# A change to a kernel

A Trainium2 kernel in Tile. Each change is traced through the code before it is run; then its result is given, and at the end why.

## The inputs

From the reference program:

~~~python
D_MODEL = 1024
BATCH = 1
SEQ = 512
DEPTH = 1
HEAD_DIM = 64
D_MIX = D_MODEL
N_HEADS_A = (D_MIX // 2) // HEAD_DIM
N_KV_A = 2
N_HEADS_B = (D_MIX // 2) // HEAD_DIM
DILATED_CONFIGS = ((128, 1), (512, 4), (2048, 16))
Q_BLOCK = 128
GRID_W = 64
ROPE_THETA = 10000.0
D_FF = 2816
EPS = 1e-6
NEG_INF = -1e30
A_Q = N_HEADS_A * HEAD_DIM
A_KV = N_KV_A * HEAD_DIM
B_QKV = N_HEADS_B * HEAD_DIM
QKV_COLS = A_Q + 2 * A_KV + 3 * B_QKV
QKV_SPLITS = (A_Q, A_Q + A_KV, A_Q + 2 * A_KV, A_Q + 2 * A_KV + B_QKV, A_Q + 2 * A_KV + 2 * B_QKV)
DEPTH_2 = 2
A_HEADS = 4
A_QK_DIM = 64
A_V_DIM = 2 * A_QK_DIM
A_QK_COLS = A_HEADS * 2 * A_QK_DIM
A_WIDTH = A_HEADS * A_V_DIM
ROPE_THETA_2 = 500000.0
ROPE_DIM = A_QK_DIM // 4
NEG_INF_2 = -1e30
C_WIDTH = 512
CONV_WIDTH = 3
R_HEADS = 4
R_QK_DIM = 64
R_V_DIM = 2 * R_QK_DIM
R_QK_COLS = R_HEADS * R_QK_DIM
R_WIDTH = R_HEADS * R_V_DIM
R_CHUNK = 128
RET_THETA = 10000.0
N_BRANCH = 3
BRANCH_WIDTH = 512
IN_COLS = sum(SPLIT_SIZES)
def setup_inputs(seed=0):
    out = dict(first_inputs(seed))
    for name, value in second_inputs(seed + 1).items():
        if name != "x":
            out[name + "_2"] = value
    return out
def setup_inputs(seed=0):
    import zlib
    import numpy as np
    out = dict(_drawn_inputs(seed))
    spreads = {}
    factors = {'ffn1_post_g': 3.504,
     'mix_post_g': 3.168,
     'q_norm_g': 6.005,
     'k_norm_g': 5.891,
     'ffn2_pre_g': 5.113,
     'ffn2_post_g': 6.965,
     'norm_g_2': 6.168,
     'attn_lambda_2': 2.84,
     'attn_subln_g_2': 200.0,
     'final_norm_g_2': 158.902}
    for name, (base, spread) in spreads.items():
        noise = np.random.default_rng([zlib.crc32(name.encode()), seed]).standard_normal(out[name].shape)
        drawn = base * np.exp(spread * noise) if base else spread * noise
        out[name] = __import__('jax').numpy.asarray(drawn.astype(out[name].dtype))
    for name, factor in factors.items():
        out[name] = (out[name] * factor).astype(out[name].dtype)
    return out
~~~

## The kernel

This version passes the check below. Parts that the changes do not touch are left out, as marked.

~~~python
import math
from collections import deque
from contextlib import ExitStack
import numpy as np
import concourse.bass as bass
import concourse.tile as tile
from concourse import mybir
from concourse.masks import make_identity
from concourse._compat import with_exitstack
F32 = mybir.dt.float32
F32R = mybir.dt.float32r
AF = mybir.ActivationFunctionType
ALU = mybir.AluOpType
AX = mybir.AxisListType
P = 128
T = 512
NT = T // P
D = 1024
KT = D // P
D_FF = 2816
FT = D_FF // P
EPS = 1e-6
LANES = {"a": 1, "r": 2}
BEHIND = {"a": 4000.0, "r": 2000.0}
SLACK = 0.0
POOL = 1
EAGER = 1000.0
STEPS = {"a": 2, "r": 3}
N_SLOTS = 71
N_PIECES = 2672
UNIT = 8
RAW_BUFS = 4
HL_BUFS = 5
FETCH_LEAD = 5
SPLIT_LEAD = 2
BIG = 1e30
VEC = {}
N_VEC = 0
# ... lines 39 to 46 left out
TABLES = ["ax_cos", "ax_sin", "rb_cos", "rb_sin", "df_cos", "df_sin", "rt_cos", "rt_sin",
          "causal", "decay0", "decay1", "decay2", "decay3"]
PERM = np.r_[0:16, 32:48, 16:32, 48:64]
class Clock:
    HOP = 110.0
    def __init__(self):
        self.t = {"pe": 0.0, "act": 0.0, "dve": 0.0, "pool": 0.0, "sp": 0.0}
        self.dma = 0.0
        self.written = {}
        self.used = {}
        self.table = None
    @staticmethod
    def span(ap):
        if ap.shape[0] == 1 or len(ap.ap) < 2:
            return 0, 1 << 30
        pitch = ap.ap[0][0]
        lo = ap.offset % pitch if pitch else 0
        return lo, lo + 1 + sum(s * (n - 1) for s, n in list(ap.ap)[1:])
    def ready(self, *aps):
        t = 0.0
        for ap in aps:
            lo, hi = self.span(ap)
            for a, b, end in self.written.get(ap.name, ()):
                if a < hi and lo < b:
                    t = max(t, end)
        return t
    def alloc(self, name, old):
        self.used[name] = self.used.get(old, 0.0)
        self.written.pop(old, None)
# ... lines 76 to 95 left out
        psum = any(str(i.space) == bass.MemoryType.PSUM for i in ins)
# ... lines 97 to 105 left out
    def note(self, eng, fn, args, kw):
# ... lines 107 to 130 left out
        end = t + self.cost(eng, fn, outs[0], ins, kw)
# ... lines 132 to 140 left out
        for o in outs:
            self.finish(o, end)
    def finish(self, out, end):
        lo, hi = self.span(out)
        w = self.written.setdefault(out.name, [])
        w[:] = [e for e in w if not (lo <= e[0] and e[1] <= hi)]
        w.append((lo, hi, end))
class Engine:
    def __init__(self, engine, name, clock):
        self._engine, self._name, self._clock = engine, name, clock
    def __getattr__(self, fn):
        f = getattr(self._engine, fn)
        if not callable(f):
            return f
        def call(*args, **kw):
            r = f(*args, **kw)
            self._clock.note(self._name, fn, args, kw)
            return r
        return call
class Engines:
    def __init__(self, nc, clock):
        self.tensor = Engine(nc.tensor, "pe", clock)
        self.vector = Engine(nc.vector, "dve", clock)
        self.scalar = Engine(nc.scalar, "act", clock)
        self.gpsimd = Engine(nc.gpsimd, "pool", clock)
        self.sync = Engine(nc.sync, "sp", clock)
class Core:
    def __init__(self, ctx, tc, wpack, xT, vecs, tables, dilated, outT):
        self.tc, self.clock = tc, Clock()
        self.nc = Engines(tc.nc, self.clock)
        self.on = {}
        self.wpack, self.xT, self.vecs_d, self.tables_d = wpack, xT, vecs, tables
        self.dilated_d, self.outT = dilated, outT
        self.wpool = ctx.enter_context(tc.tile_pool(name="weights", bufs=1))
        self.pool = ctx.enter_context(tc.tile_pool(name="slots", bufs=1))
        self.cpool = ctx.enter_context(tc.tile_pool(name="consts", bufs=1))
        self.small = ctx.enter_context(tc.tile_pool(name="small", bufs=6))
        self.psum = ctx.enter_context(tc.tile_pool(name="psum", bufs=1, space=bass.MemoryType.PSUM))
# ... lines 179 to 191 left out
        self.sb = [3, 4]
        self.si = 0
    def nm(self, s):
        self.uid += 1
        return f"{s}_{self.uid}"
    def slot(self, dtype=F32, name="s"):
        assert self.free_slots, "no slot left"
        i = self.free_slots.popleft()
        self.low = min(self.low, len(self.free_slots))
        t = self.seen(f"s{i}", self.pool.tile([P, T], dtype, tag=f"s{i}", name=self.nm(name)))
        self.slot_of[id(t)] = (i, t)
        return t
    def free(self, *ts):
        for t in ts:
            i, _ = self.slot_of.pop(id(t))
            self.free_slots.append(i)
    def cols(self, n, name="c"):
        return self.small.tile([P, n], F32, tag=f"c{n}", name=self.nm(name))
    def keep(self, n, name):
        return self.small.tile([P, n], F32, tag="keep_" + name, bufs=2, name=self.nm(name))
    def bank(self, i, name="b"):
        return self.seen(f"b{i}", self.psum.tile([P, T], F32, tag=f"b{i}", name=self.nm(name)))
    def seen(self, tag, t):
        self.clock.alloc(t.name, self.on.get(tag))
        self.on[tag] = t.name
        return t
    def gnext(self):
        self.gi += 1
        return self.gb[(self.gi - 1) % len(self.gb)]
    def gbank(self):
        return self.bank(self.gnext(), "g")
    def scores_banks(self, n):
        self.si += n
        return [self.sb[(self.si - n + i) % len(self.sb)] for i in range(n)]
    def vec(self, name, k=0, n=1):
        c = VEC[name] + k
        return self.vecs[:, c : c + n]
    def _fetch(self):
        u = self.fetched
        raw = self.seen(f"wr{u % RAW_BUFS}", self.wpool.tile([P, UNIT * P], F32, tag=f"wr{u % RAW_BUFS}", name=f"wr_{u}"))
        if u == 0:
            h = UNIT * P // 4
            for i in range(4):
                self.nc.sync.dma_start(out=raw[:, i * h : (i + 1) * h], in_=self.wpack[u][:, i * h : (i + 1) * h])
        else:
            self.nc.sync.dma_start(out=raw, in_=self.wpack[u])
        self.raw[u] = raw
        self.fetched += 1
    def split_eng(self, u):
        if u >= N_PIECES // UNIT - 3:
            return self.nc.vector
        return self.nc.gpsimd if u < self.pool_until else self.light(1200.0)
    def _split(self, eng=None):
# ... lines 245 to 247 left out
        h = self.seen(f"wh{u % HL_BUFS}", self.wpool.tile([P, UNIT * P], F32R, tag=f"wh{u % HL_BUFS}", name=f"wh_{u}"))
        l = self.seen(f"wl{u % HL_BUFS}", self.wpool.tile([P, UNIT * P], F32R, tag=f"wl{u % HL_BUFS}", name=f"wl_{u}"))
# ... lines 250 to 262 left out
        units = N_PIECES // UNIT
# ... lines 264 to 271 left out
    def add_bg(self, q, gen):
        self.queues[q].append([gen, None])
    def step(self, q, i=0):
        queue = self.queues[q]
        e = queue[i]
        try:
            e[1] = next(e[0])
        except StopIteration:
            del queue[i]
# ... lines 281 to 301 left out
    def tick(self, n=1):
        for q in ("a", "r"):
            for _ in range(n * STEPS[q]):
                i = self.can(q)
                if i is None:
                    break
                self.step(q, i)
    def drain(self, until=None):
        while (self.queues["a"] or self.queues["r"]) and not (until and until()):
# ... lines 311 to 316 left out
            if not moved:
# ... lines 318 to 321 left out
                else:
                    self.step("a")
    def mm3(self, ps, wh, wl, xh, xl, start, stop):
        mm = self.nc.tensor.matmul
        mm(ps, wh, xh, start=start, stop=False)
        mm(ps, wh, xl, start=False, stop=False)
        mm(ps, wl, xh, start=False, stop=stop)
    def gemm(self, ps, xs, descs, hooks=()):
        n = len(descs)
        for k in range(n):
            if k in hooks:
                hooks[k]()
            wh, wl = self.pieces([descs[k]])
            xh, xl = xs[k]
            self.mm3(ps, wh, wl, xh, xl, k == 0, k == n - 1)
            if k % 2 == 1:
                self.tick()
    def gemm_k_outer(self, pss, xs, desc, n, prep=None):
        for k in range(n):
            if prep is not None:
                prep(k)
            for j, ps in enumerate(pss):
                wh, wl = self.pieces([desc(j, k)])
                xh, xl = xs[k]
                self.mm3(ps, wh, wl, xh, xl, k == 0, k == n - 1)
            self.tick(2)
    def gemm_tok(self, xs, desc):
        pss = [self.gbank() for _ in range(NT)]
        n = len(xs)
        for k in range(n):
            wh, wl = self.pieces([desc(j, k) for j in range(4)])
            xh, xl = xs[k]
            for j in range(NT):
                s = slice(j * P, (j + 1) * P)
                self.mm3(pss[j], xh[:, s], xl[:, s], wh, wl, k == 0, k == n - 1)
            self.tick(2)
        return pss
    def copy(self, dst, src):
        t = self.clock.t
        if t["act"] <= t["dve"] + 120.0:
            self.nc.scalar.copy(dst, src)
        else:
            self.nc.vector.tensor_copy(dst, src)
    def scaled_col(self, ps, col, name):
        t = self.slot(F32, name)
        if self.clock.t["act"] <= self.clock.t["dve"]:
            self.nc.scalar.activation(t, ps, AF.Copy, scale=col)
        else:
            self.nc.vector.tensor_scalar(t, ps, col, None, ALU.mult)
        return t
    def light(self, extra):
        t = self.clock.t
        return self.nc.gpsimd if POOL and t["pool"] + extra < t["dve"] else self.nc.vector
    def hl(self, src, col=None, hname="h"):
        h, l = self.slot(F32R, hname), self.slot(F32R, hname + "l")
        if col is None:
            self.nc.scalar.copy(h, src)
            self.nc.vector.tensor_sub(l, src, h.bitcast(F32))
        else:
            self.nc.scalar.activation(h, src, AF.Copy, scale=col)
            self.nc.vector.scalar_tensor_tensor(l, src, col, h.bitcast(F32), ALU.mult, ALU.subtract)
        return h, l
    def scaled(self, ps, rbc, name="e"):
        t = self.slot(F32, name)
        self.nc.vector.tensor_mul(t, ps, rbc)
        return t
    def pow_cols(self, ps, n, scale):
        ms = self.cols(n, "ms")
        self.nc.vector.tensor_scalar(ms, ps, scale, EPS, ALU.mult, ALU.add)
        r = self.cols(n, "r")
        self.nc.gpsimd.tensor_tensor(r, ms, self.neghalf[:, 0:n], ALU.pow)
        return r
    def stat_cols(self, parts, bank, scale, js=range(NT)):
        ps = self.bank(bank, "stat")
        for i, j in enumerate(js):
            for n, p in enumerate(parts):
                self.nc.tensor.matmul(ps[:, i : i + 1], p[:, j * P : (j + 1) * P], self.ones,
                                      start=n == 0, stop=n == len(parts) - 1)
        return self.pow_cols(ps[:, 0 : len(js)], len(js), scale)
    def bcast(self, r, bank, js=range(NT)):
        ps = self.bank(bank, "bc")
        for i, j in enumerate(js):
            self.nc.tensor.transpose(ps[:, j * P : (j + 1) * P], r[:, i : i + 1].to_broadcast([P, P]), self.ident)
        return ps
    def widen(self, r):
        wide = self.slot(F32, "wide")
        self.nc.scalar.copy(wide.rearrange("p (j c n) -> p j c n", j=NT, c=2), r.unsqueeze(3).to_broadcast([P, NT, 2, 64]))
        return wide
    def start_norm(self):
        self.nparts = []
        self.ncount = 0
    def add_square(self, src, eng=None):
        sq = self.slot(F32, "sq")
        self.nc.scalar.activation(sq, src, AF.Square)
        self.ncount += 1
        if self.ncount == 1:
            self.nparts.append(sq)
        else:
            a = self.nparts[0]
            (eng or self.nc.vector).tensor_add(a, a, sq)
            self.free(sq)
    def end_norm(self, bank):
        r = self.stat_cols(self.nparts, bank, 1.0 / D)
        self.free(*self.nparts)
        return r
# ... lines 427 to 439 left out
        sqs = [self.slot(F32, "sq") for _ in range(split)]
# ... lines 441 to 443 left out
        def evac(i, ps, hs):
            d = KT - split + i
            nc.scalar.activation(sqs[i][:, hs], ps[:, hs], AF.Square)
            nc.scalar.activation(fs[d][:, hs], ps[:, hs], AF.Copy, scale=g(d))
            nc.vector.tensor_add(acc[:, hs], acc[:, hs], sqs[i][:, hs])
# ... lines 449 to 452 left out
        def mul(i):
            if i < len(items):
                h, k = items[i]
                nc.vector.tensor_mul(fs[k][:, halves[h]], fs[k][:, halves[h]], rps[h][:, halves[h]])
# ... lines 457 to 470 left out
        def low(i):
            h, k = items[i]
            hs = halves[h]
            xh, xl = self.xg[k]
            nc.vector.scalar_tensor_tensor(xl[:, hs], self.x[k][:, hs], self.vec(next_g, k), xh[:, hs].bitcast(F32),
                                           ALU.mult, ALU.subtract)
        done = [0]
        def item(i):
            while done[0] <= min(i, len(items) - 1):
                j = done[0]
                if j == 0:
                    mul(0)
                    add(0)
                    mul(1)
                add(j + 1)
                mul(j + 2)
                low(j)
                done[0] += 1
# ... lines 489 to 509 left out
        def stat_b():
            rps["r"] = self.stat_cols(parts, 7, 1.0 / D, (2, 3))
            self.free(*parts, *sqs)
        def bcast_b():
            rps[1] = self.bcast(rps["r"], 4, (2, 3))
# ... lines 515 to 524 left out
            def prep(k):
                self.xg.append(self.hl(self.x[k], self.vec(gname, k), "xg"))
                if k > 0:
                    self.add_square(self.x[k - 1], nc.gpsimd)
                if k % 2 == 1:
                    self.split_cap += 1
                    self._split()
# ... lines 532 to 559 left out
    def entered(self):
        r = self.end_norm(7)
        self.rcol = self.keep(NT, "rcol")
        self.nc.vector.tensor_copy(self.rcol, r)
    def entered2(self):
        ps = self.bcast(self.rcol, 6)
        self.rbc = self.slot(F32, "rbc")
        self.nc.scalar.copy(self.rbc, ps)
    def leave(self):
        for h, l in self.xg:
            self.free(h, l)
        self.xg = None
        self.free(self.rbc)
        self.rbc = None
    def ffn(self, p, next_g):
# ... lines 575 to 577 left out
        waiting = deque()
        def load(g, u):
            t = self.scaled(g, self.rbc, "t")
            nc.scalar.activation(t, t, AF.Silu)
            waiting.append((t, self.scaled(u, self.rbc, "u")))
        def act():
            if waiting:
                t, v = waiting.popleft()
                nc.vector.tensor_mul(v, v, t)
                self.free(t)
                gs.append(self.hl(v, None, "g"))
                self.free(v)
        def first():
            load(pss[0], pss[1])
            load(pss[2], pss[3])
# ... lines 593 to 622 left out
    def load_table(self, name):
        t = self.slot(F32, name)
        self.nc.sync.dma_start(out=t, in_=self.tables_d[TABLES.index(name)])
        return t
    def transposed(self, src, bank, name):
        ps = self.bank(bank, name)
        for j in range(NT):
            s = slice(j * P, (j + 1) * P)
            self.nc.tensor.transpose(ps[:, s], src[:, s], self.ident)
        return ps
    def pipeline(self, work):
        last = max(i + lag for i, (_, stages) in enumerate(work) for _, lag in stages)
        at = [[] for _ in range(last + 1)]
        for i, (u, stages) in enumerate(work):
            for n, (fn, lag) in enumerate(stages):
                at[i + lag].append((n, fn, u))
        for step in at:
            for _, fn, u in sorted(step, key=lambda e: e[0]):
                yield from fn(u)
    def attention(self, pairs, out):
        nc = self.nc
        rows = (slice(0, 64), slice(64, 128))
        units = [(p, qt) for p in range(len(pairs)) for qt in range(NT)]
        ps_of, pt_of, l_of, v_of, rl_of, o_of = {}, {}, {}, {}, {}, {}
        def scores(u):
            p, qt = u
            yield lambda: pairs[p]["ready"]()
            q, k, bias = pairs[p]["q"](), pairs[p]["k"](), pairs[p]["bias"]
            if qt == 0:
                l_of[p] = self.cols(2 * NT, "l")
            qs = slice(qt * P, (qt + 1) * P)
            sb = self.scores_banks(2)
            yield [*q, *k], sb
            ss = [self.bank(b, "sc") for b in sb]
            for i, (a, b) in enumerate(((0, 0), (0, 1), (1, 0))):
                for c in range(2):
                    nc.tensor.matmul(ss[c], q[a][rows[c], qs], k[b][rows[c], :], start=i == 0, stop=i == 2)
            for c in range(2):
                m = self.cols(1, "m")
                t = self.slot(F32, "p")
                lc = l_of[p][:, 2 * qt + c : 2 * qt + c + 1]
                if bias is None:
                    nc.vector.tensor_reduce(m, ss[c], AX.X, ALU.max, negate=True)
                    nc.scalar.activation(t, ss[c], AF.Exp, bias=m, accum_out=lc)
                else:
                    b = bias[:, (3 - qt) * P : (3 - qt) * P + T]
                    nc.vector.tensor_tensor_reduce(t, ss[c], b, 1.0, 3.0e38, ALU.add, ALU.min, m)
                    nc.scalar.activation(t, t, AF.Exp, bias=m, scale=-1.0, accum_out=lc)
                ps_of[p, qt, c] = t
            yield
        def turn(u):
            p, qt = u
            for c in range(2):
                t = ps_of.pop((p, qt, c))
                yield [t], (5 + c,)
                tp = self.transposed(t, 5 + c, "pt")
                self.free(t)
                pt = self.slot(F32, "pT")
                self.copy(pt, tp)
                pt_of[p, qt, c] = pt
            yield
        def pv(u):
            p, qt = u
            pts = [pt_of.pop((p, qt, c)) for c in range(2)]
            yield pts, (7,) if qt == 0 else ()
            if qt == 0:
                v_of[p] = self.bank(7, "pv")
            qs = slice(qt * P, (qt + 1) * P)
            for kb in range(NT):
                for c in range(2):
                    nc.tensor.matmul(v_of[p][rows[c], qs], pairs[p]["v"](kb, c), pts[c][:, kb * P : (kb + 1) * P],
                                     start=kb == 0, stop=kb == NT - 1)
            self.free(*pts)
            if qt == NT - 1:
                o = self.slot(F32, "o")
                nc.scalar.copy(o, v_of.pop(p))
                o_of[p] = o
                rl = self.cols(2 * NT, "rl")
                nc.vector.reciprocal(rl, l_of.pop(p))
                rl_of[p] = self.widen(rl.rearrange("p (j c) -> p j c", c=2))
                pairs[p]["done"]()
            yield
        def close(u):
            p, qt = u
            if qt < NT - 1:
                return
            o, rl = o_of.pop(p), rl_of.pop(p)
            yield [rl], ()
            rb = self.transposed(rl, self.gnext(), "bc2")
            self.free(rl)
            nc.vector.tensor_mul(o, o, rb)
            out.append(self.hl(o, None, "hd"))
            self.free(o)
            yield
        yield from self.pipeline([(u, ((turn, 2), (scores, 0), (pv, 3), (close, 4))) for u in units])
    def mix(self):
# ... lines 719 to 734 left out
        def rope_a():
# ... lines 736 to 744 left out
            ps = self.transposed(vaT, 6, "va")
            va.append(self.slot(F32, "va"))
            nc.scalar.copy(va[0], ps)
            self.free(vaT)
            yield
            order = (4, 0, 1, 2, 3)
            rs = []
            for i in order:
                yield [sqs[i]], (7,)
                st = self.bank(7, "qkstat")
                for j in range(NT):
                    self.nc.tensor.matmul(st[:, 2 * j : 2 * j + 2], sqs[i][:, j * P : (j + 1) * P], self.halves,
                                          start=True, stop=True)
                self.free(sqs[i])
                rs.append(self.pow_cols(st[:, 0 : 2 * NT], 2 * NT, 1.0 / 64).rearrange("p (j c) -> p j c", c=2))
            wides = []
            def widen():
                if rs:
                    yield [rs[0]], ()
                    wides.append(self.widen(rs.pop(0)))
            yield from widen()
            for i in order:
                yield from widen()
                yield [wides[0]], (6,)
                rb = self.transposed(wides[0], 6, "bc2")
                self.free(wides.pop(0))
                t = raw[i]
                nc.vector.scalar_tensor_tensor(t, t, self.kg if i == 4 else self.qg, rb, ALU.mult, ALU.mult)
# ... lines 773 to 777 left out
        vb = []
        for j, ps in enumerate(pss):
            vb.append(self.scaled_col(ps, rc[:, j : j + 1], "vb"))
        heads, ends = [], []
        kb_, qb_ = {}, {}
        def dense_done(t):
            self.free(*qk[1 + t])
            if t == 3:
                self.free(*qk[0], va[0])
        def dilated_done(p):
            self.free(*qb_[p])
            self.free(*kb_[p])
            if p == 3:
                ends.append(p)
        pairs = [dict(q=lambda t=t: qk[1 + t], k=lambda: qk[0], bias=None, ready=lambda t=t: 0 in qk and t + 1 in qk, done=lambda t=t: dense_done(t),
                      v=lambda kb, c: va[0][:, kb * P + c * 64 : kb * P + c * 64 + 64]) for t in range(4)]
        pairs += [dict(q=lambda p=p: qb_[p], k=lambda p=p: kb_[p], bias=self.dilated, ready=lambda p=p: p in qb_ and p in kb_, done=lambda p=p: dilated_done(p),
                       v=lambda kb, c, p=p: vb[kb][:, (2 * p + c) * 64 : (2 * p + c + 1) * 64]) for p in range(4)]
        for p in range(4):
            for base, scale, dest in ((10, 1.0, kb_), (6, -0.125, qb_)):
# ... lines 798 to 800 left out
                self.gemm(ps, self.xg, [("w_qkv", 0, k, sel) for k in range(KT)])
                if p == 0 and dest is kb_:
                    self.gb, self.sb = [0, 1, 2], [3, 4]
                    self.add_bg("a", self.attention(pairs, heads))
                t = self.slot(F32, "qkb")
                nc.vector.scalar_tensor_tensor(t, ps, scale, self.rbc, ALU.mult, ALU.mult)
                self.add_bg("r", self.rope(t, rb_cos, rb_sin, self.mask16, dest, p))
        self.leave()
        self.gb, self.sb = [0], [1, 2, 3, 4]
        self.drain(lambda: ends)
        self.free(rb_cos, rb_sin, *vb)
        def desc(k, d):
            if k < 4:
                return ("w_out", 0, np.r_[k * 64 : k * 64 + 64, (k + 4) * 64 : (k + 5) * 64], d)
            return W("w_out", 0, k, d)
# ... lines 816 to 818 left out
    def layer(self, li, entered):
# ... lines 820 to 823 left out
            self.gb = [0, 1, 2, 3, 5, 4]
            self.gi = 0
            pss = [self.gbank() for _ in range(4)]
            self.gemm_k_outer(pss, self.xg, desc, KT)
        else:
            pss = self.begin_group(f"norm_g{li}", desc)
        df_cos, df_sin = self.load_table("df_cos"), self.load_table("df_sin")
        rt_cos, rt_sin = self.load_table("rt_cos"), self.load_table("rt_sin")
        causal = self.load_table("causal")
        aq, ak = {}, {}
        for n in range(4):
            ps = self.gbank()
            hooks = {0: {5: self.entered}, 1: {4: self.entered2}}.get(n, ())
            self.gemm(ps, self.xg, [W(w, li, k, 4 + n) for k in range(KT)], hooks)
            if n == 0:
                held = ps
                continue
            if n == 1:
                for i, p in enumerate(pss):
                    t = self.slot(F32, "aq")
                    nc.vector.scalar_tensor_tensor(t, p, -0.125, self.rbc, ALU.mult, ALU.mult)
                    self.add_bg("r", self.rope(t, df_cos, df_sin, self.mask8, aq, i))
                self.add_bg("r", self.rope(self.scaled(held, self.rbc, "ak"), df_cos, df_sin, self.mask8, ak, 0))
            self.add_bg("r", self.rope(self.scaled(ps, self.rbc, "ak"), df_cos, df_sin, self.mask8, ak, n))
        rc = self.rcol
        def tokens(base, name):
            pss = self.gemm_tok(self.xg, lambda j, k: W(w, li, k, base + j))
            return [self.scaled_col(ps, rc[:, j : j + 1], name) for j, ps in enumerate(pss)]
        avs = tokens(8, "av")
        raw_a, raw_r, a_out, r_out, c_out = [], [], [], [], []
        rvs = tokens(36, "rv")
        self.gb, self.sb = [0, 1, 2], [3, 4]
        rqk = [{}, {}]
        def heads():
            def between():
                self.free(df_cos, df_sin, causal, *avs)
            def ready():
                self.free(rt_cos, rt_sin)
                return [self.load_table(f"decay{h}") for h in range(4)]
            def end(decay):
                self.free(*decay, *rvs, *(t for i in range(2) for hl in rqk[i].values() for t in hl))
            yield from self.pipeline(self.diff_attention(li, aq, ak, avs, causal, raw_a, between)
                                     + self.retention(rqk[0], rqk[1], rvs, ready, raw_r, end))
        self.add_bg("a", heads())
        for n in range(2):
            for i, base in enumerate((32, 34)):
                off = (base + n) * P
                sel = np.r_[off + PERM, off + 64 + PERM]
                ps = self.gbank()
                self.gemm(ps, self.xg, [(w, li, k, sel) for k in range(KT)])
                self.add_bg("r", self.rope(self.scaled(ps, self.rbc, "rqk"), rt_cos, rt_sin, self.mask16, rqk[i], n))
        convs = {}
        def conv(c, u, t, b):
            y = t
            nc.vector.tensor_mul(u, u, t)
            yield
            wc = [self.vec(f"conv{li}", 4 * i + c) for i in range(3)]
            nc.vector.tensor_scalar(y, u, wc[2], None, ALU.mult)
            nc.vector.scalar_tensor_tensor(y[:, 1:T], u[:, 0 : T - 1], wc[1], y[:, 1:T], ALU.mult, ALU.add)
            yield
            nc.vector.scalar_tensor_tensor(y[:, 2:T], u[:, 0 : T - 2], wc[0], y[:, 2:T], ALU.mult, ALU.add)
            self.free(u)
            yield
            nc.vector.tensor_mul(y, y, b)
            self.free(b)
            convs[c] = y
            yield
        for c in range(4):
            got = []
            for base in (16, 24, 20):
                ps = self.gbank()
                self.gemm(ps, self.xg, [W(w, li, k, base + c) for k in range(KT)])
                got.append(self.scaled(ps, self.rbc, "cv"))
            self.add_bg("r", conv(c, *got))
        zs = {}
        for name, base in (("c", 28), ("a", 12), ("r", 40)):
            for n in range(4):
                ps = self.gbank()
                self.gemm(ps, self.xg, [W(w, li, k, base + n) for k in range(KT)])
                zs[name, n] = self.scaled(ps, self.rbc, "z" + name)
        def finish():
            for name, src, out in (("c", convs, c_out), ("a", raw_a, a_out), ("r", raw_r, r_out)):
                for n in range(4):
                    yield lambda: n in src if src is convs else len(src) > n
                    z = zs.pop((name, n))
                    nc.scalar.activation(z, z, AF.Silu)
                    nc.vector.tensor_mul(z, z, src[n])
                    self.free(src[n])
                    yield
                    out.append(self.hl(z, None, name))
                    self.free(z)
                    yield
# ... lines 916 to 918 left out
        def gate(i, d):
            ps = self.gbank()
            self.gemm(ps, self.xg, [W(w, li, k, 44 + 8 * i + d) for k in range(KT)])
            return self.scaled(ps, self.rbc, "gate")
# ... lines 923 to 925 left out
        for d in range(KT):
            gs = ahead.pop(d, None) or [gate(i, d) for i in range(3)]
            m = None
            for g in gs:
                nc.scalar.activation(g, g, AF.Sigmoid)
            for i in (1, 0, 2):
# ... lines 932 to 937 left out
                else:
                    nc.vector.tensor_add(m, m, g)
                    self.free(g)
            merged.append(self.hl(m, None, "mg"))
            self.free(m)
        for br in brs:
# ... lines 944 to 947 left out
        if li == 0:
            self.xg = []
            self.start_norm()
            for d in range(KT):
                ps = self.gbank()
                self.gemm(ps, merged, [desc(k, d) for k in range(KT)])
                nc.vector.tensor_add(self.x[d], self.x[d], ps)
                self.xg.append(self.hl(self.x[d], self.vec("norm_g1", d), "xg"))
                self.add_square(self.x[d], nc.gpsimd)
        else:
# ... lines 958 to 960 left out
    def final(self, xs, desc):
# ... lines 962 to 970 left out
        acc = self.nparts[0]
        sqs = [self.slot(F32, "sq") for _ in range(split)]
        kept = {}
        def evac(i, ps, hs):
            d = KT - split + i
            x = self.x[d][:, hs]
            nc.vector.tensor_add(x, x, ps[:, hs])
            nc.scalar.activation(sqs[i][:, hs], x, AF.Square)
            nc.scalar.activation(x, x, AF.Copy, scale=self.vec("final_g", d))
            if i < split - 1:
                nc.vector.tensor_add(acc[:, hs], acc[:, hs], sqs[i][:, hs])
        half = T // 2
        outs = {}
        def store(h, d, r, eng=nc.vector):
            hs = slice(h * half, (h + 1) * half)
            if d % 4 == 0:
                outs[h, d // 4] = self.wpool.tile([P, 4 * half], F32, tag=f"wr{2 * h + d // 4}", name=f"out_{h}_{d}")
            o = outs[h, d // 4]
            eng.tensor_mul(o[:, d % 4 * half : (d % 4 + 1) * half], self.x[d][:, hs], r[:, hs])
            n = 2 if h == 1 else 4
            if d % n == n - 1:
                nc.sync.dma_start(out=self.outT[d - n + 1 : d + 1, :, hs].rearrange("k p t -> p k t"),
                                  in_=o[:, (d % 4 - n + 1) * half : (d % 4 + 1) * half].rearrange("p (k t) -> p k t", k=n))
        parts = [acc, sqs[-1]]
        step = 0
        for h in range(2):
            hs = slice(h * half, (h + 1) * half)
            for i in range(split):
                ps = self.bank(3 * h + i, "pf")
                for k in range(KT):
                    if h == 0:
                        kept[i, k] = self.pieces([desc(k, KT - split + i)])
                    self.mm3(ps[:, hs], *kept[i, k], xs[k][0][:, hs], xs[k][1][:, hs], k == 0, k == KT - 1)
                    step += h
                    if step == 4:
                        r = self.stat_cols(parts, 7, 1.0 / D, (0, 1))
                    elif step == 10:
                        rps = self.bcast(r, 6, (0, 1))
                    elif 10 < step <= 10 + KT:
                        store(0, step - 11, rps)
                evac(i, ps, hs)
        r = self.stat_cols(parts, 7, 1.0 / D, (2, 3))
        rps = self.bcast(r, 4, (2, 3))
        rb = self.slot(F32, "rb")
        nc.scalar.copy(rb[:, half:T], rps[:, half:T])
        for d in range(KT):
            pool = d in (3, 5)
            store(1, d, rb if pool else rps, nc.gpsimd if pool else nc.vector)
    def lambdas(self, li):
        nc = self.nc
        lam_init = 0.8 - 0.6 * math.exp(-0.3 * li)
        lam = self.cpool.tile([P, 1], F32, name=f"lam{li}")
        gsub = self.cpool.tile([P, 1], F32, name=f"gsub{li}")
# ... lines 1024 to 1038 left out
    def diff_attention(self, li, q, k, vs, causal, out, done):
        nc = self.nc
        rows = (slice(0, 64), slice(64, 128))
        lam, gsub = self.lam[li]
        w_of, t_of, v_of, n_of = {}, {}, {}, {}
        def scores(u):
            h, qt = u
            yield lambda: h in q and h in k
            n = (qt + 1) * P
            qs = slice(qt * P, (qt + 1) * P)
            l_cols = self.cols(2, "dl")
            pp = []
            sb = self.scores_banks(2)
            yield [*q[h], *k[h]], sb
            ss = [self.bank(b, "dsc") for b in sb]
            for i, (a, b) in enumerate(((0, 0), (0, 1), (1, 0))):
                for c in range(2):
                    nc.tensor.matmul(ss[c][:, 0:n], q[h][a][rows[c], qs], k[h][b][rows[c], 0:n], start=i == 0, stop=i == 2)
            for c in range(2):
                p = self.slot(F32, "dp")
                m = self.cols(1, "dm")
                nc.vector.tensor_tensor_reduce(p[:, 0:n], ss[c][:, 0:n], causal[:, (3 - qt) * P : T], 1.0, 3.0e38,
                                               ALU.add, ALU.min, m)
                nc.scalar.activation(p[:, 0:n], p[:, 0:n], AF.Exp, bias=m, scale=-1.0, accum_out=l_cols[:, c : c + 1])
                pp.append(p)
            yield
            r = self.cols(2, "dr")
            nc.vector.reciprocal(r, l_cols)
            nc.vector.tensor_mul(r[:, 1:2], r[:, 1:2], lam)
            nc.vector.tensor_scalar(pp[1][:, 0:n], pp[1][:, 0:n], r[:, 1:2], None, ALU.mult)
            nc.vector.scalar_tensor_tensor(pp[0][:, 0:n], pp[0][:, 0:n], r[:, 0:1], pp[1][:, 0:n], ALU.mult, ALU.subtract)
            self.free(pp[1])
            w_of[u] = pp[0]
            if qt == NT - 1:
                self.free(*q[h])
                self.free(*k[h])
            yield
        def turn(u):
            h, qt = u
            n = (qt + 1) * P
            p = w_of.pop(u)
            yield [p], (5,)
            tp = self.bank(5, "dpt")
            for j in range(qt + 1):
                s = slice(j * P, (j + 1) * P)
                nc.tensor.transpose(tp[:, s], p[:, s], self.ident)
            self.free(p)
            pt = self.slot(F32, "dpT")
            self.copy(pt[:, 0:n], tp[:, 0:n])
            t_of[u] = pt
            yield
        def pv(u):
            h, qt = u
            pt = t_of.pop(u)
            yield [pt], (7,) if qt == 0 else ()
            if qt == 0:
                v_of[h] = self.bank(7, "dv")
            for kb in range(qt + 1):
                nc.tensor.matmul(v_of[h][:, qt * P : (qt + 1) * P], pt[:, kb * P : (kb + 1) * P],
                                 vs[kb][:, h * P : (h + 1) * P], start=kb == 0, stop=kb == qt)
            self.free(pt)
            if qt == NT - 1:
                o, sq = self.head_norm1(v_of.pop(h))
                ss = self.cols(NT, "ss")
                nc.vector.tensor_reduce(ss, by_token(sq), AX.X, ALU.add)
                self.free(sq)
                n_of[h] = o, self.pow_cols(ss, NT, 1.0 / P)
                if h == 3:
                    done()
            yield
        def by_token(t):
            return t.rearrange("p (j n) -> p j n", j=NT)
        def norm2(u):
            h, qt = u
            if qt == NT - 1:
                yield [n_of[h][1]], ()
                o, r = n_of[h]
                nc.vector.tensor_mul(by_token(o), by_token(o), r.unsqueeze(2).to_broadcast([P, NT, P]))
                yield
        def norm3(u):
            h, qt = u
            if qt == NT - 1:
                o, _ = n_of.pop(h)
                yield [o], (6,)
                tp = self.transposed(o, 6, "dnT")
                self.free(o)
                t = self.slot(F32, "dn")
                nc.scalar.activation(t, tp, AF.Copy, scale=gsub)
                out.append(t)
                yield
        units = [(h, qt) for h in range(4) for qt in range(NT)]
        return [(u, ((turn, 2), (scores, 0), (pv, 3), (norm2, 4), (norm3, 6))) for u in units]
    def head_norm1(self, ps):
        sq = self.slot(F32, "hsq")
        self.nc.scalar.activation(sq, ps, AF.Square)
        o = self.slot(F32, "ho")
        self.nc.scalar.copy(o, ps)
        return [o, sq]
    def head_norm2(self, st):
        st.append(self.stat_cols([st[1]], self.gnext(), 1.0 / P))
        self.free(st[1])
    def head_norm3(self, st):
        o, _, r = st
        self.nc.vector.tensor_mul(o, o, self.bcast(r, 6))
        return o
    def retention(self, q, k, vs, ready, out, done):
        nc = self.nc
        s_of, v_of, n_of, decay = {}, {}, {}, []
        def scores(u):
            h, kb = u
            if h == 0 and kb == 0:
                yield lambda: len(q) == 2 and len(k) == 2
                decay.extend(ready())
            r = slice((h % 2) * 64, (h % 2) * 64 + 64)
            n = T - kb * P
            kh, kl = k[h // 2]
            qh, ql = q[h // 2]
            sb = self.scores_banks(1)
            yield [kh, kl, qh, ql], sb
            s = self.bank(sb[0], "rsc")
            self.mm3(s[:, 0:n], kh[r, kb * P : (kb + 1) * P], kl[r, kb * P : (kb + 1) * P],
                     qh[r, kb * P : T], ql[r, kb * P : T], True, True)
            t = self.slot(F32, "rs")
            nc.vector.tensor_mul(t[:, 0:n], s[:, 0:n], decay[h][:, 0:n])
            s_of[u] = t
            yield
        def pv(u):
            h, kb = u
            t = s_of.pop(u)
            yield [t], (7,) if kb == 0 else ()
            if kb == 0:
                v_of[h] = self.bank(7, "rv")
            nc.tensor.matmul(v_of[h][:, kb * P : T], vs[kb][:, h * P : (h + 1) * P], t[:, 0 : T - kb * P],
                             start=kb == 0, stop=kb == NT - 1)
            self.free(t)
            if kb == NT - 1:
                n_of[h] = self.head_norm1(v_of.pop(h))
                if h == 3:
                    done(decay)
            yield
        def norm2(u):
            h, kb = u
            if kb == NT - 1:
                yield [n_of[h][1]], ()
                self.head_norm2(n_of[h])
                yield
        def norm3(u):
            h, kb = u
            if kb == NT - 1:
                yield [n_of[h][2]], (6,)
                out.append(self.head_norm3(n_of.pop(h)))
                yield
        units = [(h, kb) for h in range(4) for kb in range(NT)]
        return [(u, ((scores, 0), (pv, 3), (norm2, 5), (norm3, 7))) for u in units]
    def begin(self):
        nc = self.nc
        self.vecs = self.cpool.tile([P, N_VEC], F32, name="vecs")
        n = VEC["lam0"]
        nc.scalar.dma_start(out=self.vecs[:, 0:n], in_=self.vecs_d[:, 0:n])
        self.x = [self.slot(F32, "x") for _ in range(KT)]
        for k in range(KT):
            nc.sync.dma_start(out=self.x[k], in_=self.xT[k])
            if k in (0, 2, 4, 6):
                self._fetch()
        warm = self.cpool.tile([P, 1], F32, name="warm")
        nc.vector.memset(warm, 0.0)
        nc.scalar.activation(warm, warm, AF.Copy, scale=1.0)
        self.ident = self.cpool.tile([P, P], F32, name="ident")
        make_identity(self.tc.nc, self.ident)
        self.ones = self.cpool.tile([P, 1], F32, name="ones")
        nc.vector.memset(self.ones, 1.0)
        self.neghalf = self.cpool.tile([P, 40], F32, name="neghalf")
        nc.gpsimd.memset(self.neghalf, -0.5)
        self.dilated = self.cpool.tile([P, 896], F32, name="dilated")
        self.halves = self.vec("halves", 0, 2)
        self.half_g = {}
        for p in ("ffn1", "ffn2"):
            self.half_g[p] = self.cpool.tile([P, KT], F32, name=p + "_half_g")
            nc.gpsimd.tensor_scalar(self.half_g[p], self.vec(p + "_post_g", 0, KT), 0.5, None, ALU.mult)
        self.qg = self.cpool.tile([P, 1], F32, name="qg")
        nc.gpsimd.tensor_scalar(self.qg, self.vec("q_norm_g"), 0.125, None, ALU.mult)
        self.kg = self.vec("k_norm_g")
        self.mask16 = [i ^ 16 for i in range(32)]
        self.mask8 = [i ^ 8 if i < 16 else i for i in range(32)]
        self.pending = None
        self.lam = {}
    def run(self):
        self.begin()
        self.ffn("ffn1", "mix_pre_g")
        self.mix()
        for li in range(2):
            self.add_bg("r", self.lambdas(li))
        self.ffn("ffn2", "norm_g0")
        self.layer(0, False)
        self.layer(1, True)
        assert len(self.order) == N_PIECES
def W(name, i, k, n):
    return (name, i, k, n)
def block(inputs, desc):
    name, i, k, n = desc
    w = inputs[name][i]
    rows = slice(k * P, (k + 1) * P) if isinstance(k, int) else k
    w = w[rows]
    return w[:, n * P : (n + 1) * P] if isinstance(n, int) else w[:, n]
@with_exitstack
def kernel_body(ctx: ExitStack, tc: tile.TileContext, order, *aps):
    with tc.manual_schedule():
        core = Core(ctx, tc, *aps)
        core.run()
    order.extend(core.order)
def rope_tables():
    f = np.float32
    pos = np.arange(T)
    def angles(p, freqs):
        return p.astype(f)[:, None] * freqs.astype(f)[None, :]
    def both(cos, sin):
        return [np.tile(cos, (2, 1)).astype(f), np.tile(sin, (2, 1)).astype(f)]
# ... lines 1256 to 1264 left out
    def paired(fr, order, half, dims):
        a = angles(pos, fr).astype(np.float64)
        cos, sin = np.ones((64, T)), np.zeros((64, T))
        for r, d in enumerate(order):
            if d < dims:
                cos[r] = np.cos(a[:, d % half])
                sin[r] = np.sin(a[:, d % half]) * (-1 if d < half else 1)
        return both(cos, sin)
# ... lines 1273 to 1278 left out
    p, j = np.arange(P)[:, None], np.arange(T)[None, :]
    out.append(np.where(j <= 384 + p, 0.0, BIG))
    for h in range(4):
        lg = math.log(1.0 - 2.0 ** (-5.0 - h))
        d = j - p
        out.append(np.where(d >= 0, np.exp(np.maximum(d, 0) * lg) * 0.125, 0.0))
    return np.ascontiguousarray(np.stack(out).astype(f))
def dilated_table():
    diff = np.arange(896)[None, :] - 384 - np.arange(P)[:, None]
    count = ((np.abs(diff) <= 64).astype(int) + ((np.abs(diff) <= 256) & (diff % 4 == 0)) + (diff % 16 == 0))
    return np.where(count > 0, -np.log(np.maximum(count, 1)), BIG).astype(np.float32)
def pack_vectors(inp):
    f = np.float32
    v = np.zeros((P, N_VEC), f)
    def put(name, a):
        v[:, VEC[name] : VEC[name] + a.shape[1]] = a
# ... lines 1295 to 1297 left out
    put("q_norm_g", np.tile(inp["q_norm_g"][0], 2)[:, None])
    put("k_norm_g", np.tile(inp["k_norm_g"][0], 2)[:, None])
# ... lines 1300 to 1306 left out
def kernel(**inputs):
# ... lines 1308 to 1311 left out
    units = N_PIECES // UNIT
# ... lines 1313 to 1319 left out
    aps = [nc.dram_tensor("wpack", (units, P, UNIT * P), dt, kind="ExternalInput").ap()]
    for n in ("xT", "vecs", "tables", "dilated"):
        aps.append(nc.dram_tensor(n, arrays[n].shape, dt, kind="ExternalInput").ap())
    aps.append(nc.dram_tensor("out_0_dram", (KT, P, T), dt, kind="ExternalOutput").ap())
# ... lines 1324 to 1334 left out
~~~

## The check

Each version is built for the chip and then run in the instruction-level simulator with its race detector on. The run must end, and the outputs must be finite and agree with the reference within bounds. A version can fail by a data race, a semaphore race, a deadlock, NaN or inf, wrong values, a read of memory that it has not written, or a refusal by the build. The simulator fills memory that was never written with NaN and refuses most reads of bytes that still belong to an earlier tile. Tile gives a tile its slot at its first write; tiles of one tag take their slots in the order in which the code first writes them, while other ready work may be reordered; a deadlock over slots is found when the kernel is built. The race detector takes semaphore waits and drains, with what follows from them, as order. Queue order serves between TensorE's matmuls and transposes, except in the row-tile case below; on another engine it does not order a compute instruction's write after an earlier compute instruction's read, whatever the distance. It also counts as data races, when nothing orders them, two engines on one PSUM bank and 32-partition quadrant, reads included; two matmuls from different row tiles of one tiling mode into one bank and quadrant; and two Pool instructions in which different Q7 cores both read or both write the same 16 partitions, the cores being counted from each operand's start partition. A wait on an engine's compute instruction covers its earlier compute instructions. Most reads of SBUF or PSUM bytes last written under another tensor's name are refused, padding included.

## Change 1, to the kernel above

~~~diff
--- before.py
+++ after.py
@@ -860,8 +860,8 @@
             def ready():
                 self.free(rt_cos, rt_sin)
                 return [self.load_table(f"decay{h}") for h in range(4)]
-            def end(decay):
-                self.free(*decay, *rvs, *(t for i in range(2) for hl in rqk[i].values() for t in hl))
+            def end(p):
+                self.free(*rqk[0][p], *rqk[1][p])
             yield from self.pipeline(self.diff_attention(li, aq, ak, avs, causal, raw_a, between)
                                      + self.retention(rqk[0], rqk[1], rvs, ready, raw_r, end))
         self.add_bg("a", heads())
@@ -1119,8 +1119,8 @@
             h, qt = u
             if qt == NT - 1:
                 o, _ = n_of.pop(h)
-                yield [o], (6,)
-                tp = self.transposed(o, 6, "dnT")
+                yield [o], (5,)
+                tp = self.transposed(o, 5, "dnT")
                 self.free(o)
                 t = self.slot(F32, "dn")
                 nc.scalar.activation(t, tp, AF.Copy, scale=gsub)
@@ -1134,62 +1134,87 @@
         o = self.slot(F32, "ho")
         self.nc.scalar.copy(o, ps)
         return [o, sq]
-    def head_norm2(self, st):
-        st.append(self.stat_cols([st[1]], self.gnext(), 1.0 / P))
-        self.free(st[1])
-    def head_norm3(self, st):
-        o, _, r = st
-        self.nc.vector.tensor_mul(o, o, self.bcast(r, 6))
-        return o
     def retention(self, q, k, vs, ready, out, done):
         nc = self.nc
-        s_of, v_of, n_of, decay = {}, {}, {}, []
+        rows = (slice(0, 64), slice(64, 128))
+        s_of, v_of, o_of, r_of, decay, vhl = {}, {}, {}, {}, [], []
         def scores(u):
-            h, kb = u
-            if h == 0 and kb == 0:
+            p, kb = u
+            if u == (0, 0):
                 yield lambda: len(q) == 2 and len(k) == 2
                 decay.extend(ready())
-            r = slice((h % 2) * 64, (h % 2) * 64 + 64)
+                for v in vs[:-1]:
+                    vhl.append(self.hl(v, None, "rvh"))
+                    self.free(v)
+                    yield
             n = T - kb * P
-            kh, kl = k[h // 2]
-            qh, ql = q[h // 2]
-            sb = self.scores_banks(1)
-            yield [kh, kl, qh, ql], sb
-            s = self.bank(sb[0], "rsc")
-            self.mm3(s[:, 0:n], kh[r, kb * P : (kb + 1) * P], kl[r, kb * P : (kb + 1) * P],
-                     qh[r, kb * P : T], ql[r, kb * P : T], True, True)
-            t = self.slot(F32, "rs")
-            nc.vector.tensor_mul(t[:, 0:n], s[:, 0:n], decay[h][:, 0:n])
-            s_of[u] = t
+            sb = self.scores_banks(2)
+            yield [*k[p], *q[p]], sb
+            ss = [self.bank(b, "rsc") for b in sb]
+            for i, (a, b) in enumerate(((0, 0), (0, 1), (1, 0))):
+                for c in range(2):
+                    nc.tensor.matmul(ss[c][:, 0:n], k[p][a][rows[c], kb * P : (kb + 1) * P], q[p][b][rows[c], kb * P : T],
+                                     start=i == 0, stop=i == 2)
+            got = []
+            for c in range(2):
+                t = self.slot(F32, "rs")
+                nc.vector.tensor_mul(t[:, 0:n], ss[c][:, 0:n], decay[2 * p + c][:, 0:n])
+                if kb == NT - 1:
+                    got.append((t,))
+                    continue
+                h, l = self.slot(F32R, "rsh"), self.slot(F32R, "rsl")
+                nc.scalar.copy(h[:, 0:n], t[:, 0:n])
+                self.light(600.0).tensor_sub(l[:, 0:n], t[:, 0:n], h.bitcast(F32)[:, 0:n])
+                self.free(t)
+                got.append((h, l))
+            s_of[u] = got
             yield
         def pv(u):
-            h, kb = u
-            t = s_of.pop(u)
-            yield [t], (7,) if kb == 0 else ()
-            if kb == 0:
-                v_of[h] = self.bank(7, "rv")
-            nc.tensor.matmul(v_of[h][:, kb * P : T], vs[kb][:, h * P : (h + 1) * P], t[:, 0 : T - kb * P],
-                             start=kb == 0, stop=kb == NT - 1)
-            self.free(t)
+            p, kb = u
+            n = T - kb * P
+            for c, t in enumerate(s_of.pop(u)):
+                h = slice((2 * p + c) * P, (2 * p + c + 1) * P)
+                yield t, (6 + c,) if kb == 0 else ()
+                if kb == 0:
+                    v_of[c] = self.bank(6 + c, "rv")
+                ps = v_of[c][:, kb * P : T]
+                if kb < NT - 1:
+                    vh, vl = vhl[kb]
+                    self.mm3(ps, vh[:, h], vl[:, h], t[0][:, 0:n], t[1][:, 0:n], kb == 0, False)
+                else:
+                    nc.tensor.matmul(ps, vs[kb][:, h], t[0][:, 0:n], start=False, stop=True)
+                self.free(*t)
             if kb == NT - 1:
-                n_of[h] = self.head_norm1(v_of.pop(h))
-                if h == 3:
-                    done(decay)
+                o_of[p] = [self.head_norm1(v_of.pop(c)) for c in range(2)]
+                self.free(*decay[2 * p : 2 * p + 2])
+                done(p)
+                if p == 1:
+                    self.free(vs[-1], *(t for hl in vhl for t in hl))
             yield
         def norm2(u):
-            h, kb = u
+            p, kb = u
             if kb == NT - 1:
-                yield [n_of[h][1]], ()
-                self.head_norm2(n_of[h])
+                sqs = [sq for _, sq in o_of[p]]
+                yield sqs, (5,)
+                ps = self.bank(5, "stat")
+                for c, sq in enumerate(sqs):
+                    for j in range(NT):
+                        nc.tensor.matmul(ps[:, NT * c + j : NT * c + j + 1], sq[:, j * P : (j + 1) * P], self.ones,
+                                         start=True, stop=True)
+                self.free(*sqs)
+                r_of[p] = self.pow_cols(ps[:, 0 : 2 * NT], 2 * NT, 1.0 / P)
                 yield
         def norm3(u):
-            h, kb = u
+            p, kb = u
             if kb == NT - 1:
-                yield [n_of[h][2]], (6,)
-                out.append(self.head_norm3(n_of.pop(h)))
+                r = r_of.pop(p)
+                for c, (o, _) in enumerate(o_of.pop(p)):
+                    yield [r], (5,)
+                    nc.vector.tensor_mul(o, o, self.bcast(r[:, c * NT : (c + 1) * NT], 5))
+                    out.append(o)
                 yield
-        units = [(h, kb) for h in range(4) for kb in range(NT)]
-        return [(u, ((scores, 0), (pv, 3), (norm2, 5), (norm3, 7))) for u in units]
+        units = [(p, kb) for p in range(2) for kb in range(NT)]
+        return [(u, ((pv, 1), (scores, 0), (norm2, 2), (norm3, 3))) for u in units]
     def begin(self):
         nc = self.nc
         self.vecs = self.cpool.tile([P, N_VEC], F32, name="vecs")
~~~

### Trace

1. Hunks in diff order.
   - `end(p)` in `layer` now frees only `rqk[0][p]` and `rqk[1][p]`; decay and `rvs` are freed elsewhere.
   - `norm3` of `diff_attention` moves from bank 6 to bank 5.
   - `head_norm2` and `head_norm3` are removed.
   - `retention` works on head pairs `(p, kb)`. It splits `vs[:-1]` into `vhl` slots, takes two score banks, makes `rsh`/`rsl` slots, accumulates in banks 6 and 7, and uses bank 5 for `stat` and `bc`. Columns of tag `c8` replace those of tag `c4`.
   - The unit list is 8 long, with lags `pv` 1, `scores` 0, `norm2` 2, `norm3` 3. Before, they were 3, 0, 5, 7.

2. `end(p)`. `done(p)` runs in `pv` at `kb == NT - 1`. Unit (0,3) is index 3 of retention, and its scores run one step before its pv, so pair 0's q and k have no later reader: (1,0) reads `k[1]` and `q[1]`. `decay[0:2]` is freed at the same place, after `scores` of (0,3) read `decay[1]`. Pair 1 uses `decay[2:4]`. Each tile is freed once. Closed.

3. Score matmuls. `ss[0]` gets rows 0:64 and `ss[1]` gets rows 64:128. These are different row tiles, so would they meet in one bank? `scores_banks(2)` with `self.sb = [3, 4]` gives 3 and 4 in some order, so each bank sees one row tile. Both operands of a matmul use the same `rows[c]`. The three terms are high·high, k-high·q-low and k-low·q-high, with start only at i=0. Values agree with the old `mm3`. Closed.

4. The split. `nc.scalar.copy(h[:, 0:n], t[:, 0:n])` is SBUF to SBUF. `self.light(600.0).tensor_sub(...)` may land on Pool, with l, t and h all in SBUF. The Trainium skill forbids Pool PSUM operands, and this has none. For kb=0, n=512; for kb=2, n=256; for kb=3, n=128 and the unsplit `(t,)` is kept. Reads in `pv` are `t[0][:, 0:n]` and `t[1][:, 0:n]`, exactly the columns written. `vhl` has three entries (kb 0 to 2), and kb=3 reads `vs[kb]`, still F32 and not yet freed. `vhl` is filled during `scores` of (0,0), which runs a step before its pv. Closed.

5. Accumulation in `v_of[c]`. At kb=0, `mm3(..., True, False)` starts over columns 0:512. At kb=1 it adds to 128:512, at kb=2 to 256:512, and at kb=3 a plain matmul adds to 384:512 with `start=False`. One start per bank agrees with the skill's rule on `first_mm`. Columns 0:128 need only kb=0 because of causality. Values are right, provided the bank is held alone.

6. Is bank 7 held alone? `pipeline` puts unit i, stage lag L into `at[i + lag]` and sorts by stage number. The work list is 16 diff units (i = 0..15), then 8 retention units (i = 16..23). Diff pv has lag 3 and stage number 2; retention pv has lag 1 and stage number 0.
   - First trips: diff (0,0) is i=0, its pv falls at step 3 and takes bank 7. Diff (0,3) is i=3, at step 6, and evacuates it. Diff (1,0) is at step 7. No overlap among diff heads.
   - Last head: diff (3,0) is i=12, pv at step 15, where `v_of[h] = self.bank(7, "dv")` is taken. Diff (3,1) is at step 16, (3,2) at step 17, (3,3) at step 18. Only at step 18 does `self.head_norm1(v_of.pop(h))` read the tile.
   - Retention (0,0) is i=16, so its pv falls at step 17.

7. Step 17 in detail. Sorted by stage number, it holds diff `turn` of (3,3), retention `pv` of (0,0), retention `scores` of (0,1), diff `pv` of (3,2), and later norm stages. Retention `pv` therefore runs before the diff `pv` of the same step. For c=0 it takes `self.bank(6, "rv")`. For c=1 it takes `self.bank(7, "rv")` and its `mm3` writes that tile with start true. The "dv" tile of tag `b7` still has matmuls due at step 17 for columns 256:384 and at step 18 for 384:512, then the Square and copy reads on ScalarE.

8. Could something hold the retention pv back until step 18 is over? It yields `t, (6 + c,)`, which names bank 7, and `can` is left out. `yield from fn(u)` keeps all of `heads()` one generator, however, so diff pv (3,2) cannot be issued until retention pv (0,0) has gone through. No waiting in the queue can swap them. The other attention generator on queue "a" does not alter this order either.

9. Could tag `b7` have a second slot? The pool is `tile_pool(name="psum", bufs=1, ...)` and `bank` passes only `tag=f"b{i}"`, so there is one slot. "rv" gets that slot at its first write, which needs "dv" released, and the release depends on all accessors of "dv". Those accessors include matmuls the code issues after the "rv" write, on the same TensorE stream and under `tc.manual_schedule()`. The "rv" write waits on them, and they stand behind it. The cycle is closed on every schedule. The old lag of 3 put the first retention pv at step 19, after step 18, which is why the old kernel had no such cycle.

10. Remaining places, briefly. For pair 1, retention (1,0) is i=20, pv at step 21; (0,3) is i=19, pv at step 20, which evacuates both banks first. Diff norm3 of (3,3) is at step 21 on bank 5; retention norm2 of (0,3) is also at step 21 on bank 5. Each use is written and evacuated within its stage, so those are sequential. Bank 5 is also used by diff turn, whose last call is at step 17.

11. `norm2` writes `ps[:, 0:8]` column by column, each with start and stop. `pow_cols` takes 8 of the 40 `neghalf` columns. `norm3` broadcasts `r[:, 0:4]` and then `r[:, 4:8]`. The `c8` tag has 6 buffers; its other takers are in `attention` and `rope_a`, and that count stays open but is not needed for the finding. Peak slot use cannot be formed in full from the printed lines.

12. Weighing. Arithmetic, operands, row tiles and frees hold. The lag of 1 puts the first write of retention's bank 7 tile at step 17, while the last diff head keeps bank 7 through step 18. That follows from the printed lists and is met on every schedule, when slots are assigned at build. The forecast is a deadlock over the single slot of tag `b7`.

Verdict before the run: it deadlocks (chance of passing: 4 in 100).

### Result

The version deadlocked.

~~~text
DeadlockException: Deadlock detected!
Tile rv_1303_10048 (needed by I-10049, InstMatmult from kernel.py::156) is waiting for a slot of tag 'b7' of pool 'psum' (bufs=1); all of that tag's slots are held by dv_1275_9909.
Tile wr_199_10197 (needed by I-10198, InstDMACopy from kernel.py::156) is waiting for a slot of tag 'wr3' of pool 'weights' (bufs=1); all of that tag's slots are held by wr_195_9921.
If the tiles on a line above must be live at the same time, raise bufs= for their tag or give some of them another tag.
  line 1350, in kernel: with tile.TileContext(nc) as tc:
~~~

## Trying a fix

Steps 6 to 9 of the trace found this fault: rv_1303_10048 is the pair's c=1 tile at step 17, dv_1275_9909 the last diff head's, held through step 18. The wr3 line (wr_199_10197, wr_195_9921) is likely fallout. Two empty units move the first retention pv to step 19.

~~~diff
--- before.py
+++ after.py
@@ -1215,5 +1215,5 @@
                 yield
         units = [(p, kb) for p in range(2) for kb in range(NT)]
-        return [(u, ((pv, 1), (scores, 0), (norm2, 2), (norm3, 3))) for u in units]
+        return [(None, ())] * 2 + [(u, ((pv, 1), (scores, 0), (norm2, 2), (norm3, 3))) for u in units]
     def begin(self):
         nc = self.nc
~~~

Retention becomes i = 18 to 25: scores start at step 18, pv at 19, after the last dv reads are written. Lag 1 stays, so only one unit's split scores wait in slots, while a lag of 3 would hold three. Bank 5 meets diff norm3 at step 21 and retention norm2 at step 23. The empty units add no yields. Left-out pacing in can, slot use around zs and numeric bounds remain the risk. Chance of passing: 85 in 100.

The patched version passed the check.

The run confirms that two empty units remove the deadlock and that slots and values pass; the patched version was not run on a chip. The patch cures the fault for the check and keeps the change's lag of 1. It gives up the overlap of retention's first scores with the diff stages of steps 16 and 17. The `wr3` reading and the pacing in `can` rest on left-out lines.

## Why change 1 failed

By the stated check a tile takes its slot at its first write, and with one slot that write waits for the last access to the tag's previous tile. Here matmuls of the last two diff units into the "dv" tile stand behind the "rv" write in TensorE's own order, so neither side can go on. Before the change, `(pv, 3)` gave 16 + 3 = 19 for the first retention pv, after step 18. One empty unit would give step 18, where stage number 0 still precedes stage number 2 (not run).

On a chip. The build stops while the instructions are being ordered, so no program exists and nothing reaches a chip.

The trace in hindsight. The forecast was right. Steps 6 and 7 decided it, and step 9 closed the cycle with the single slot. One phrase is false: step 9 says "`bank` passes only `tag=f"b{i}"`"; it also passes the shape, `F32` and `name`, though no `bufs`. Step 8 admits that `can` is left out and rests on the single generator instead. Step 11 left the `c8` count and the slot use open; the message names neither, and the patched version, which keeps those lines at later steps, passed the check with them.

To carry over. When a change alters stage lags or the order of the stages, or adds a bank to a stage, in work lists joined into one pipeline, compute the step and in-step order of the new first write to each one-slot bank and of the last access to its previous tile.
